# A change to a kernel

A Trainium2 kernel in Tile. Each change is traced through the code before it is run; then its result is given, and at the end why.

## The inputs

From the reference program:

~~~python
D_MODEL = 1024
BATCH = 1
SEQ = 2048
DEPTH = 1
ATT_HEADS = 16
ATT_KV_HEADS = 4
ATT_HEAD_DIM = 64
ATT_W = ATT_HEADS * ATT_HEAD_DIM
KV_W = ATT_KV_HEADS * ATT_HEAD_DIM
WINDOW = 128
BLOCK = 128
ROPE_THETA = 10000.0
SSD_HEADS = 8
SSD_HEAD_DIM = 64
SSD_W = SSD_HEADS * SSD_HEAD_DIM
SSD_GROUPS = 2
SSD_HPG = SSD_HEADS // SSD_GROUPS
SSD_STATE = 128
SSD_CONV = 5
CHUNK = 128
N_DIR = 2
XBC_W = SSD_W + 2 * SSD_GROUPS * SSD_STATE
MEM_LEN = 256
MEM_HEADS = 4
MEM_HEAD_DIM = 128
MEM_W = MEM_HEADS * MEM_HEAD_DIM
MIX_W = ATT_W + SSD_W + MEM_W
SPLIT_SIZES = (ATT_W, KV_W, KV_W, ATT_W, SSD_W, XBC_W, N_DIR * SSD_HEADS, MEM_W, MEM_W)
IN_W = ATT_W + 2 * KV_W + ATT_W + SSD_W + XBC_W + N_DIR * SSD_HEADS + 2 * MEM_W
EPS = 1e-6
kernel_name = "hymba_style_bidir_swa_ssd_memxattn_layer"
_drawn_inputs = setup_inputs
def setup_inputs(seed: int = 0) -> dict:
    key = jax.random.key(seed)
    ks = jax.random.split(key, 20)
    f32 = jnp.float32
    x = jax.random.normal(ks[0], (BATCH, SEQ, D_MODEL), f32)
    mem = jax.random.normal(ks[1], (BATCH, MEM_LEN, D_MODEL), f32)
    norm_mem_w = 1.0 + 0.02 * jax.random.normal(ks[2], (D_MODEL,), f32)
    norm_in_w = 1.0 + 0.02 * jax.random.normal(ks[3], (DEPTH, D_MODEL), f32)
    w_in = jax.random.normal(ks[4], (DEPTH, D_MODEL, IN_W), f32) * D_MODEL ** -0.5
    attn_sink = 0.5 * jax.random.normal(ks[5], (DEPTH, ATT_HEADS), f32)
    conv_w = jax.random.normal(ks[6], (DEPTH, SSD_CONV, XBC_W), f32) * SSD_CONV ** -0.5
    conv_b = 0.01 * jax.random.normal(ks[7], (DEPTH, XBC_W), f32)
    u = jax.random.uniform(ks[8], (DEPTH, N_DIR, SSD_HEADS), f32)
    dt0 = jnp.exp(u * (math.log(0.1) - math.log(0.001)) + math.log(0.001))
    dt_bias = dt0 + jnp.log(-jnp.expm1(-dt0))
    a_log = jnp.log(jax.random.uniform(ks[9], (DEPTH, N_DIR, SSD_HEADS), f32,
                                       minval=1.0, maxval=16.0))
    d_skip = 1.0 + 0.1 * jax.random.normal(ks[10], (DEPTH, SSD_HEADS), f32)
    ssd_norm_w = 1.0 + 0.02 * jax.random.normal(ks[11], (DEPTH, SSD_W), f32)
    w_mem_kv = jax.random.normal(ks[12], (DEPTH, D_MODEL, 2 * MEM_W), f32) * D_MODEL ** -0.5
    w_out = jax.random.normal(ks[13], (DEPTH, MIX_W, D_MODEL), f32) * MIX_W ** -0.5
    norm_out_w = 1.0 + 0.02 * jax.random.normal(ks[14], (D_MODEL,), f32)
    return {"x": x, "mem": mem, "norm_mem_w": norm_mem_w, "norm_in_w": norm_in_w,
            "w_in": w_in, "attn_sink": attn_sink, "conv_w": conv_w, "conv_b": conv_b,
            "dt_bias": dt_bias, "a_log": a_log, "d_skip": d_skip, "ssd_norm_w": ssd_norm_w,
            "w_mem_kv": w_mem_kv, "w_out": w_out, "norm_out_w": norm_out_w}
def setup_inputs(seed=0):
    import zlib
    import numpy as np
    out = dict(_drawn_inputs(seed))
    spreads = {}
    factors = {'norm_mem_w': 8.0,
     'norm_in_w': 4.575,
     'attn_sink': 8.0,
     'conv_b': 61.448,
     'd_skip': 28.024,
     'ssd_norm_w': 51.672,
     'norm_out_w': 8.258}
    for name, (base, spread) in spreads.items():
        noise = np.random.default_rng([zlib.crc32(name.encode()), seed]).standard_normal(out[name].shape)
        drawn = base * np.exp(spread * noise) if base else spread * noise
        out[name] = jnp.asarray(drawn.astype(out[name].dtype))
    for name, factor in factors.items():
        out[name] = (out[name] * factor).astype(out[name].dtype)
    return out
~~~

## The kernel

This version passes the check below. Parts that the changes do not touch are left out, as marked.

~~~python
from contextlib import ExitStack
import numpy as np
import concourse.bass as bass
import concourse.tile as tile
from concourse import mybir
from concourse.masks import make_identity
from concourse._compat import with_exitstack
F32 = mybir.dt.float32
F32R = mybir.dt.float32r
AF = mybir.ActivationFunctionType
ALU = mybir.AluOpType
PSUM = bass.MemoryType.PSUM
DRAM = bass.MemoryType.DRAM
P = 128
L = 2048
D = 1024
KT = D // P
NB = L // P
CH = 512
NPER = L // CH
NG = 4
NV = 272
MEM = 256
XW = CH + P
EPS = 1e-6
NEG = -1.0e30
WO1 = 9
WO_K = (0, 1, 2, 3, 12, 13, 14, 15, 8, 9, 10, 11, 4, 5, 6, 7)
T_K, T_XBC, T_Z, T_QM, T_GM = 16, 18, 26, 30, 34
def as32(ap):
    return ap.bitcast(F32)
def as32r(ap):
    return ap.bitcast(F32R)
@with_exitstack
def layer(ctx: ExitStack, tc: tile.TileContext, a: dict):
    nc = tc.nc
    def pool(name, bufs=1, space=None, stack=ctx, side="left"):
        kw = {} if space is None else {"space": space}
        return stack.enter_context(tc.tile_pool(name=name, bufs=bufs, side=side,
                                                reuse_waits="pool" if space == DRAM else "tile", **kw))
    const = pool("const")
    dram = pool("dram", space=DRAM)
# ... lines 43 to 46 left out
    sp = pool("sp")
    rx = ExitStack()
    st_ = pool("st_", stack=rx, side="right")
    wsp = pool("wsp", 3)
    wx = ExitStack()
    xhl = pool("xhl", 8, stack=wx)
    misc = pool("misc", 1, stack=wx)
    k_d = dram.tile([2, P, 2, L], F32, name="k_d")
    q_d = [dram.tile([2, P, 2, CH], F32, name=f"q_d{i}") for i in range(2)]
    xn_d = dram.tile([KT, P, L], F32, name="xn_d")
    xbc_d = dram.tile([8, P, L], F32, name="xbc_d")
    z_d = dram.tile([4, P, L], F32, name="z_d")
    y_d = dram.tile([4, P, L], F32, name="y_d")
    st_d = dram.tile([NB, 2, P, 512], F32, name="st_d")
    hb_d = dram.tile([NB, P, 512], F32, name="hb_d")
    f_d = dram.tile([NB * 16, P], F32, name="f_d")
    ef_d = dram.tile([NB * 16, P], F32, name="ef_d")
    mk_d = dram.tile([4, P, 2 * MEM], F32, name="mk_d")
    v_d = dram.tile([NB, P, 256], F32, name="v_d")
    mv_d = dram.tile([2, 2, P, 512], F32, name="mv_d")
    xr_d = dram.tile([NB, P, D], F32, name="xr_d")
    mix_d = dram.tile([16, P, L], F32, name="mix_d")
    turn = {"s": 0, "t": 0, "o": 0}
    until = {"s": [0.0] * 2, "t": [0.0] * 2, "o": [0.0]}
    def bank(pl, name):
        if name in turn:
            until[name][turn[name] % len(until[name])] = clock[0] + 3.0
            turn[name] += 1
        return pl.tile([P, 512], F32, name=name)
    def slot(name, n=1):
        while True:
            u = until[name]
            t = max(u[(turn[name] + i) % len(u)] for i in range(n))
            if t <= clock[0]:
                return
            yield max(t - clock[0], 0.1)
    def reads(name, us, back=1):
        u = until[name]
        u[(turn[name] - back) % len(u)] = clock[0] + us
    tc_order = ctx.enter_context(tc.manual_schedule(engines={mybir.EngineType.PE}))
    clock = [0.0]
    queues = {"att": [], "mem": [], "ssd": [], "inc": [], "fwd": []}
    limits = {"att": 3, "mem": 1, "ssd": 1, "inc": 1, "fwd": 1}
    active = {k: [] for k in queues}
    held = {"pm": 8, "pt": 3, "kst": 2}
    class Task:
        def __init__(self, gen):
            self.gen, self.ready, self.done = gen, 0.0, False
    def spawn(kind, gen):
        t = Task(gen)
        queues[kind].append(t)
        return t
    def advance(kind, t):
        try:
            t.ready = next(t.gen) + clock[0]
        except StopIteration:
            t.done = True
            active[kind].remove(t)
    def tick():
        for kind, q in queues.items():
            for t in list(active[kind]):
                if t.ready <= clock[0]:
                    advance(kind, t)
            while q and len(active[kind]) < limits[kind]:
                t = q.pop(0)
                active[kind].append(t)
                advance(kind, t)
    def idle(until):
        while clock[0] < until:
            tick()
            later = [t.ready for ts in active.values() for t in ts if t.ready > clock[0]]
            now = any(t.ready <= clock[0] for ts in active.values() for t in ts)
            if not now:
                clock[0] = min(later + [until])
    def need(*tasks):
        while not all(t.done for t in tasks):
            idle(clock[0] + 0.1)
    def main(gen):
        while True:
            try:
                next(gen)
            except StopIteration as e:
                return e.value
            tick()
    def take(what, n):
        while held[what] < n:
            yield 0.5
        held[what] -= n
    def mm(out, lhsT, rhs, start, stop):
        n = rhs.free_size()
        if rhs.dtype == F32R:
            clock[0] += 0.212 if n <= 160 else max(n, 256) * 0.000422
        else:
            clock[0] += max(n, 128) * 0.00167 * (0.5 if lhsT.free_size() <= 64 else 1.0)
        nc.tensor.matmul(out, lhsT=lhsT, rhs=rhs, start=start, stop=stop)
    def tr(out, in_):
        clock[0] += 0.11
        nc.tensor.transpose(out, in_, ident)
    def split3(out, pairs, start=True, stop=True):
        n = len(pairs)
        for i, (sh, sl, mh, ml) in enumerate(pairs):
            mm(out, sh, mh, start and i == 0, False)
            mm(out, sh, ml, False, False)
            mm(out, sl, mh, False, stop and i == n - 1)
            if i % 2:
                yield
    def split(hi, lo, x, eng=None):
        nc.scalar.copy(hi, x)
        (eng or nc.vector).tensor_tensor(lo, x, as32(hi), ALU.subtract)
    def load_w(src):
        n = src.shape[-1]
        with tc.high_priority(offset=400):
            ws = wsp.tile([P, D], F32, name="ws", bufs=2)
            nc.sync.dma_start(ws[:, :n], src)
            wh = wsp.tile([P, D], F32R, name="wh")
            wl = wsp.tile([P, D], F32R, name="wl")
            split(wh[:, :n], wl[:, :n], ws[:, :n])
        return wh, wl
    def proj(w, xs, o, n):
        ps = bank(ps_pj, "pj")
        yield from split3(ps[:, :n], [(w[0][:, k * P:(k + 1) * P], w[1][:, k * P:(k + 1) * P], xs[0][k][:, o:o + n],
                            xs[1][k][:, o:o + n]) for k in range(KT)])
        return ps[:, :n]
    def projs(parts, xs, n):
        pss = [bank(ps_pj, "pj") for _ in parts]
        for k in range(KT):
            for ps, (w, o) in zip(pss, parts):
                yield from split3(ps[:, :n], [(w[0][:, k * P:(k + 1) * P], w[1][:, k * P:(k + 1) * P],
                                               xs[0][k][:, o:o + n], xs[1][k][:, o:o + n])], k == 0, k == KT - 1)
            yield
        return [ps[:, :n] for ps in pss]
    def gate(ps, out):
        th = misc.tile([P, XW], F32, name="th", bufs=2)
        n = ps.shape[-1]
        nc.scalar.activation(th[:, :n], ps, AF.Tanh, scale=0.5)
        nc.vector.scalar_tensor_tensor(out, th[:, :n], 1.0, ps, ALU.add, ALU.mult)
    def rope(pa, pb, tab):
        n = tab.shape[-1]
        small = 2 * n <= XW
        def half(name):
            if small:
                return misc.tile([P, XW], F32, name="xp", bufs=4)[:, :2 * n].rearrange("p (j t) -> p j t", j=2)
            return misc.tile([P, 2, CH], F32, name=name)[:, :, :n]
# ... lines 190 to 193 left out
        hi = as32r(half("rt1"))
        split(hi, as32r(t), t)
        return hi, as32r(t)
    ident = const.tile([P, P], F32, name="ident")
    make_identity(nc, ident)
    ones = const.tile([P, P], F32, name="ones")
    nc.vector.memset(ones, 1.0)
    tri_le = const.tile([P, P], F32, name="tri_le")
    nc.gpsimd.affine_select(tri_le, ones, pattern=[[1, P]], compare_op=ALU.is_ge, fill=0.0,
                            base=0, channel_multiplier=-1)
    tri_ge = const.tile([P, P], F32, name="tri_ge")
    nc.gpsimd.affine_select(tri_ge, ones, pattern=[[-1, P]], compare_op=ALU.is_ge, fill=0.0,
                            base=0, channel_multiplier=1)
    band = const.tile([P, 3 * P], F32, name="band")
# ... lines 208 to 212 left out
    neghalf = const.tile([P, 8], F32, name="neghalf")
    nc.vector.memset(neghalf, -0.5)
    nw = const.tile([P, KT], F32, name="nw")
    nwm = const.tile([P, KT], F32, name="nwm")
    cw = const.tile([P, 8, 5], F32, name="cw")
    cb = const.tile([P, 8], F32, name="cb")
    dsk = const.tile([P, 4], F32, name="dsk")
    snw = const.tile([P, 4], F32, name="snw")
    sink = const.tile([P, 16], F32, name="sink")
    sink8 = const.tile([P, 16], F32, name="sink8")
    dtb = const.tile([P, 16], F32, name="dtb")
    aneg = const.tile([P, 16], F32, name="aneg")
    dcy = const.tile([P, NB, 2, 8], F32, name="dcy")
    head = const.tile([P, 8, 4], F32, name="head")
# ... lines 227 to 239 left out
    def rstd_cols(src, nblk):
        ss = misc.tile([P, 8], F32, name="ss", bufs=2)
        s2 = misc.tile([P, 2, 8], F32, name="s2")
        for b in range(nblk):
            for j in range(2):
                xn = misc.tile([P, XW], F32, name="cu", bufs=3)[:, :CH]
                nc.sync.dma_start(xn, src[b * P:(b + 1) * P, j * CH:(j + 1) * CH])
                nc.scalar.activation(xn, xn, AF.Square, accum_out=s2[:, j, b:b + 1])
        nc.vector.tensor_tensor(ss[:, :nblk], s2[:, 0, :nblk], s2[:, 1, :nblk], ALU.add)
        nc.vector.tensor_scalar(ss[:, :nblk], ss[:, :nblk], 1.0 / D, EPS, ALU.mult, ALU.add)
        nc.gpsimd.tensor_tensor(ss[:, :nblk], ss[:, :nblk], neghalf[:, :nblk], ALU.pow)
        return ss
    def diag(cols, n):
        dg = misc.tile([P, XW], F32, name="th", bufs=2)
        for b in range(n):
            nc.vector.tensor_scalar(dg[:, b * P:(b + 1) * P], ident, cols[:, b:b + 1], None, ALU.mult)
        return dg
    def rows_bc(dg, n, out):
        for b in range(0, n, 4):
            m = min(4, n - b) * P
            ps = bank(ps_s, "s")
            mm(ps[:, :m], ones, dg[:, b * P:b * P + m], True, True)
            nc.scalar.copy(out[:, b * P:b * P + m], ps[:, :m])
    def window(c):
        s = max(CH * c - P, 0)
        e = L if c == NPER - 1 else CH * (c + 1) - P
        return s, e
    def cols_x(c):
        s, _ = window(c)
        w = CH * (c + 1) - s
        return rstd_cols(a["x"][s:s + w, :], w // P)
    def diag_x(c, cols):
        return diag(cols, (CH * (c + 1) - window(c)[0]) // P)
    def rows_x(c, dg):
        w = CH * (c + 1) - window(c)[0]
        rb = misc.tile([P, XW], F32, name="cu", bufs=3)
        rows_bc(dg, w // P, rb)
        return rb
    def norm_x(c, rb):
        s, _ = window(c)
        w = CH * (c + 1) - s
        for kt in range(KT):
            x32 = misc.tile([P, XW], F32, name="xp", bufs=4)[:, :w]
            nc.sync.dma_start(x32, a["xT"][kt * P:(kt + 1) * P, s:s + w])
            nc.vector.scalar_tensor_tensor(x32, x32, nw[:, kt:kt + 1], rb[:, :w], ALU.mult, ALU.mult)
            nc.sync.dma_start(xn_d[kt, :, s:s + w], x32)
    def prep_x(c, rb=None, raw=None):
        s, _ = window(c)
        w = CH * (c + 1) - s
        hs, ls = [], []
        for kt in range(KT):
            x32 = misc.tile([P, XW], F32, name="xp", bufs=4)[:, :w]
            if raw is None:
                nc.sync.dma_start(x32, xn_d[kt, :, s:s + w])
            else:
                nc.vector.scalar_tensor_tensor(x32, raw[kt], nw[:, kt:kt + 1], rb[:, :w], ALU.mult, ALU.mult)
            xh = xhl.tile([P, XW], F32R, name="xh")
            xl = xhl.tile([P, XW], F32R, name="xl")
            split(xh[:, :w], xl[:, :w], x32)
            hs.append(xh)
            ls.append(xl)
        return hs, ls
    def tables(t0, n):
        tab = misc.tile([P, 3, CH], F32, name="tab")[:, :, :n]
        nc.sync.dma_start(tab, a["trig"][:, :, t0:t0 + n])
        return tab
    dts = {}
    def keys(c, xs):
        s, e = window(c)
        wa, wb = load_w(a["w_in"][T_K]), load_w(a["w_in"][T_K + 1])
        n = e - s if e - s <= CH else (e - s) // 2
        pas = yield from projs([(wa, o) for o in range(0, e - s, n)], xs, n)
        for o, pa in zip(range(0, e - s, n), pas):
            tab = tables(s + o, n)
            pb = yield from proj(wb, xs, o, n)
            for w, t in enumerate(rope(pa, pb, tab)):
                nc.sync.dma_start(k_d[w, :, :, s + o:s + o + n], as32(t))
    def values(c, xs):
        s, e = window(c)
        nb = (e - s) // P
        if "task" in dts:
            need(dts["task"])
        wv = [load_w(a["w_v"][:, j * NV:min(j + 3, KT) * NV]) for j in (0, 3, 6)]
        raw = misc.tile([P, 5, 16], F32, name="dtraw")[:, :nb]
        for b in range(nb):
            ps = bank(ps_pj, "pj")
            tl = slice(b * P, (b + 1) * P)
            yield from split3(ps[:, :NV], [(xs[0][k][:, tl], xs[1][k][:, tl], wv[k // 3][0][:, (k % 3) * NV:(k % 3 + 1) * NV],
                                 wv[k // 3][1][:, (k % 3) * NV:(k % 3 + 1) * NV]) for k in range(KT)])
            if b % 2 == 0:
                m = min(2, nb - b)
                v = misc.tile([P, XW], F32, name="cu", bufs=3)[:, :m * 256].rearrange("p (m d) -> p m d", m=m)
            nc.scalar.mul(v[:, b % 2], ps[:, :256], 0.5)
            if b % 2 == m - 1:
                nc.sync.dma_start(v_d[s // P + b - m + 1:s // P + b + 1].rearrange("b p d -> p b d"), v)
            nc.scalar.copy(raw[:, b, :], ps[:, 256:NV])
        dts["task"] = spawn("ssd", steps(s, nb, raw))
    def steps(s, nb, raw):
        yield 1.0
        dt, fc, win = (sp.tile([P, 5, 2, 8], F32, name=nm, bufs=3)[:, :nb] for nm in ("dt", "fc", "win"))
        for b in range(nb):
            dts[s // P + b] = (dt[:, b], fc[:, b], win[:, b])
        q = misc.tile([P, 5, 16], F32, name="dq")[:, :nb]
# ... lines 343 to 380 left out
        fr = misc.tile([P, 2, 2 * P], F32, name="gm")[:, :, :P]
# ... lines 382 to 386 left out
    def conv(c, xs, i):
        s, e = window(c)
        w = e - s
        wt = load_w(a["w_in"][T_XBC + i])
        raw = misc.tile([P, XW + 6], F32, name="raw", bufs=2)
        n = w if w <= CH else w // 2
        for o in range(0, w, n):
            ps = yield from proj(wt, xs, o, n)
            nc.scalar.copy(raw[:, 2 + o:2 + o + n], ps)
        if e == L:
            nc.vector.memset(raw[:, 2 + w:4 + w], 0.0)
        else:
            nc.vector.tensor_copy(raw[:, 2 + w:6 + w], head[:, i])
        o0, o1 = (s + 2 if s else 0), min(e + 2, L)
        if s:
            nc.vector.tensor_copy(head[:, i], raw[:, 2:6])
        else:
            nc.vector.memset(raw[:, 0:2], 0.0)
        cnt, r0 = o1 - o0, o0 - s
        u = misc.tile([P, XW], F32, name="cu", bufs=3)[:, :cnt]
        th = misc.tile([P, XW], F32, name="th", bufs=2)[:, :cnt]
        nc.scalar.activation(u, raw[:, r0:r0 + cnt], AF.Identity, bias=cb[:, i:i + 1], scale=cw[:, i, 0:1])
        for k in range(1, 5):
            nc.vector.scalar_tensor_tensor(u, raw[:, r0 + k:r0 + k + cnt], cw[:, i, k:k + 1], u, ALU.mult, ALU.add)
        nc.scalar.activation(th, u, AF.Tanh)
        nc.vector.scalar_tensor_tensor(u, th, 1.0, u, ALU.add, ALU.mult)
        nc.sync.dma_start(xbc_d[i, :, o0:o1], u)
    def z_gate(c, xs, i):
        w = load_w(a["w_in"][T_Z + i])
        zt = misc.tile([P, CH], F32, name="gm")
        ps = yield from proj(w, xs, CH * c - window(c)[0], CH)
        gate(ps, zt)
        nc.sync.dma_start(z_d[i, :, CH * c:CH * (c + 1)], zt)
    def heads(c, xs, g, tab):
        qo = CH * c - window(c)[0]
        wa, wb = load_w(a["w_in"][4 * g]), load_w(a["w_in"][4 * g + 1])
        pa = yield from proj(wa, xs, qo, CH)
        pb = yield from proj(wb, xs, qo, CH)
        qs = ap_.tile([P, 4, CH], F32R, name="qs", bufs=2)
        for w, t in enumerate(rope(pa, pb, tab)):
            nc.sync.dma_start(q_d[g % 2][w], as32(t))
            nc.sync.dma_start(as32(qs)[w * 64:(w + 1) * 64], q_d[g % 2][w].rearrange("(r p) j t -> (p j) r t", r=4))
        gt = ap_.tile([P, 2, CH], F32, name="gt", bufs=2)
        for u in range(2):
            ps = yield from proj(load_w(a["w_in"][4 * g + 2 + u]), xs, qo, CH)
            gate(ps, gt[:, u])
        kv = {}
        return [spawn("att", attention(c, g, i, qs, gt, kv)) for i in range(4 * c, 4 * c + 4)]
    def attention(c, g, i, qs, gt, kv):
        lo, hi = max(4 * c - 1, 0), min(4 * c + 4, NB - 1)
# ... lines 437 to 442 left out
        if i == 4 * c:
            yield from take("kst", 1)
            kst = [ap_.tile([P, 6 * P], F32R, name=nm, bufs=2) for nm in ("khh", "kll")]
# ... lines 446 to 449 left out
            vg = ap_.tile([P, 6, 64], F32, name="vg", bufs=2)
# ... lines 451 to 457 left out
        pm = ap_.tile([P, 4, 3 * P + 4], F32, name="pm", bufs=2)
        mx = ap_.tile([P, 4], F32, name="mx", bufs=3)
        den = ap_.tile([P, 4], F32, name="den", bufs=3)
# ... lines 461 to 483 left out
        pts = [ap_.tile([P, 512], F32, name="pt", bufs=3) for _ in range(nk)]
# ... lines 485 to 504 left out
        ao = ap_.tile([P, 2, P], F32, name="ao", bufs=2)
# ... lines 506 to 508 left out
    def carry(st, c, d):
        s = sp.tile([P, 512], F32, name="carry")
        nc.sync.dma_start(s, st_d[c, d])
        new = sp.tile([P, 512], F32, name="state", bufs=2)
        dec = dcy[:, c, d, :].unsqueeze(2).broadcast_to([P, 8, 64])
        nc.gpsimd.tensor_tensor(new.rearrange("p (r e) -> p r e", r=8), st.rearrange("p (r e) -> p r e", r=8),
                                dec, ALU.mult)
        nc.gpsimd.tensor_tensor(new, new, s, ALU.add)
        return new
    def ssd_load(c, g):
        dt, fc, win = dts[c]
        xc = sp.tile([P, 4, P], F32, name="xc", bufs=2)
        nc.sync.dma_start(xc, xbc_d[4 * g:4 * g + 4, :, c * P:(c + 1) * P].rearrange("j p t -> p j t"))
        fb = sp.tile([P, 2, 4, P], F32, name="fb", bufs=1)
        nc.sync.dma_start(fb, f_d[c * 16:(c + 1) * 16].rearrange("(d h) t -> d h t", d=2)[:, 4 * g:4 * g + 4, :]
                          .partition_broadcast(P))
        ee = sp.tile([P, 4, P], F32, name="b0")
        for r in range(4):
            hd = slice(4 * g + r, 4 * g + r + 1)
            nc.scalar.activation(ee[:, r], fb[:, 0, r], AF.Identity, bias=fc[:, 0, hd])
            nc.vector.scalar_tensor_tensor(ee[:, r], fb[:, 1, r], fc[:, 1, hd], ee[:, r], ALU.add, ALU.min)
        nc.scalar.activation(ee, ee, AF.Exp)
        return xc, ee
    def ssd_local(blocks):
        parts = [(c, g) for c in blocks for g in range(2)]
        nxt = ssd_load(*parts[0])
        yield 12.0
        for i, (c, g) in enumerate(parts):
            dt, fc, win = dts[c]
            if c == NB - 1 and g == 0:
                state["b"] = sp.tile([P, 512], F32, name="state", bufs=2)
                nc.vector.memset(state["b"], 0.0)
            xc, ee = nxt
            yield from slot("t")
            tt = bank(ps_t, "t")
            for j in range(3):
                tr(tt[:, j * P:(j + 1) * P], xc[:, j])
            reads("t", 1.3)
            nat = sp.tile([P, 3 * P], F32, name="nat", bufs=1)
            nc.scalar.copy(nat, tt[:, :3 * P])
            yield from slot("s")
            pc = bank(ps_s, "s")
            mm(pc[:, :P], xc[:, 2], xc[:, 3], True, True)
            reads("s", 1.5)
            cbm = sp.tile([P, 2, P], F32, name="cbm")
            nc.vector.tensor_tensor(cbm[:, 0], pc[:, :P], tri_le, ALU.mult)
            nc.vector.tensor_tensor(cbm[:, 1], pc[:, :P], tri_ge, ALU.mult)
            gg = sp.tile([P, 4, P], F32, name="b1")
            for r in range(4):
                hd = slice(4 * g + r, 4 * g + r + 1)
                nc.vector.tensor_scalar(gg[:, r], cbm[:, 0], dt[:, 0, hd], None, ALU.mult)
                nc.vector.scalar_tensor_tensor(gg[:, r], cbm[:, 1], dt[:, 1, hd], gg[:, r], ALU.mult, ALU.add)
            nc.gpsimd.tensor_tensor(gg, gg, ee, ALU.mult)
            xd = sp.tile([P, 2, 4, 64], F32, name="b2")
            for d in range(2):
                nc.gpsimd.tensor_tensor(xd[:, d], nat[:, 0:256].rearrange("p (r e) -> p r e", r=4),
                                        win[:, d, 4 * g:4 * g + 4].unsqueeze(2).broadcast_to([P, 4, 64]), ALU.mult)
            if i + 1 < len(parts):
                nxt = ssd_load(*parts[i + 1])
            yield 14.0
            yield from slot("o")
            py = bank(ps_o, "o")
            for pr in range(2):
                for u in range(2):
                    r = 2 * pr + u
                    mm(py[u * 64:(u + 1) * 64, pr * P:(pr + 1) * P], nat[:, r * 64:(r + 1) * 64], gg[:, r], True, True)
            reads("o", 1.6)
            yo = sp.tile([P, 2, P], F32, name="yo")
            for pr in range(2):
                nc.vector.scalar_tensor_tensor(yo[:, pr], xc[:, pr], dsk[:, 2 * g + pr:2 * g + pr + 1],
                                               py[:, pr * P:(pr + 1) * P], ALU.mult, ALU.add)
            nc.sync.dma_start(y_d[2 * g:2 * g + 2, :, c * P:(c + 1) * P].rearrange("j p t -> p j t"), yo)
            yield from slot("s")
            pst = bank(ps_s, "s")
            mm(pst, nat[:, 256:384], xd.rearrange("p d r e -> p (d r e)"), True, True)
            reads("s", 1.4)
            so = sp.tile([P, 2, 256], F32, name="carry")
            nc.scalar.copy(so, pst.rearrange("p (d c) -> p d c", d=2))
            nc.sync.dma_start(st_d[c, :, :, g * 256:(g + 1) * 256].rearrange("d p c -> p d c"), so)
            if g:
                nc.sync.dma_start(hb_d[c], state["b"])
                if c:
                    state["b"] = carry(state["b"], c, 1)
    def mem_project(c, xs, hd):
        qo = CH * c - window(c)[0]
        wq = load_w(a["w_in"][T_QM + hd])
        wg = load_w(a["w_in"][T_GM + hd])
        pq, pg = yield from projs([(wq, qo), (wg, qo)], xs, CH)
        qh = misc.tile([P, CH], F32R, name="qh")
        ql = misc.tile([P, CH], F32R, name="ql")
        nc.scalar.copy(qh, pq)
        nc.vector.tensor_tensor(ql, pq, as32(qh), ALU.subtract)
        gm = misc.tile([P, CH], F32, name="gmm")
        gate(pg, gm)
        mkt = misc.tile([P, 2 * MEM], F32R, name="mkt")
        nc.sync.dma_start(as32(mkt), mk_d[hd])
        mvt = misc.tile([P, 2, 2, P], F32R, name="mvt")
        nc.sync.dma_start(as32(mvt), mv_d[:, :, :, hd * P:(hd + 1) * P].rearrange("u m p d -> p u m d"))
        return spawn("mem", mem_attention(c, hd, qh, ql, gm, mkt, mvt))
    def mem_attention(c, hd, qh, ql, gm, mkt, mvt):
        yield 11.0
        pms = []
        for half in range(2):
# ... lines 612 to 618 left out
            mx = misc.tile([P, 2], F32, name="mmx", bufs=3)
            nc.vector.tensor_reduce(mx, ss.rearrange("p (j m) -> p j m", j=2), mybir.AxisListType.X, ALU.max)
            nc.vector.tensor_scalar(mx, mx, -(128.0 ** -0.5), None, ALU.mult)
            pm = misc.tile([P, 2, MEM], F32, name="mpm", bufs=2)
            den = misc.tile([P, 2], F32, name="mden", bufs=3)
# ... lines 624 to 634 left out
        for m in range(2):
# ... lines 636 to 639 left out
            hi = ap_.tile([P, 512], F32R, name="pt", bufs=3)
            nc.scalar.copy(hi, tt)
            pts.append((tt, hi))
        for m, (tt, hi) in enumerate(pts):
            lo = misc.tile([P, 512], F32R, name="mpm", bufs=2)
            nc.vector.tensor_tensor(lo, tt, as32(hi), ALU.subtract)
            pts[m] = tt, hi, lo
        yield 3.0
        yield from slot("o")
        oo = bank(ps_o, "o")
        for _ in split3(oo, [(mvt[:, 0, m], mvt[:, 1, m], pts[m][1], pts[m][2]) for m in range(2)]):
# ... lines 651 to 653 left out
        nc.vector.tensor_tensor(gm, oo, gm, ALU.mult)
        nc.sync.dma_start(mix_d[12 + hd, :, c * CH:(c + 1) * CH], gm)
    def incoming(c):
        if c == 0:
            state["f"] = sp.tile([P, 512], F32, name="state", bufs=2)
            nc.vector.memset(state["f"], 0.0)
        tl = slice(c * P, (c + 1) * P)
        cc = sp.tile([P, 2, P], F32, name="cbm")
        nc.sync.dma_start(cc, xbc_d.rearrange("(g j) p t -> p g j t", g=2)[:, :, 3, tl])
        hbt = sp.tile([P, 512], F32, name="b2")
        nc.sync.dma_start(hbt, hb_d[c])
        ef = sp.tile([P, 2, 4, P], F32, name="fb", bufs=1)
# ... lines 666 to 668 left out
        yield 7.0
        for d, st_ in enumerate((state["f"], hbt)):
            yield from slot("s")
            py = bank(ps_s, "s")
# ... lines 673 to 676 left out
            if d == 0:
                yield 0.6
        nc.gpsimd.tensor_tensor(ef[:, 0], ef[:, 0], ef[:, 1], ALU.add)
        if c < NB - 1:
            state["f"] = carry(state["f"], c, 0)
        inc[c] = ef
    inc = {}
    def forward(c):
        if c == 0:
            while not ssd_t.done:
                yield 1.0
            spawn("inc", incoming(0))
        tl = slice(c * P, (c + 1) * P)
        yy = sp.tile([P, 4, P], F32, name="b0")
        nc.sync.dma_start(yy, y_d[:, :, tl].rearrange("j p t -> p j t"))
        zz = sp.tile([P, 4, P], F32, name="b1")
        nc.sync.dma_start(zz, z_d[:, :, tl].rearrange("j p t -> p j t"))
        while c not in inc:
            yield 1.0
        nc.gpsimd.tensor_tensor(yy, yy, inc[c][:, 0], ALU.add)
        spawn("inc", incoming(c + 1)) if c < NB - 1 else None
        nc.gpsimd.tensor_tensor(yy, yy, zz, ALU.mult)
        nc.scalar.activation(zz, yy, AF.Square)
        zv = zz.rearrange("p (g j) t -> p g j t", g=2)
        nc.vector.tensor_tensor(zv[:, :, 0], zv[:, :, 0], zv[:, :, 1], ALU.add)
        yield 11.0
        yield from slot("t")
        pn = bank(ps_t, "t")
        for g in range(2):
            mm(pn[:, g:g + 1], zv[:, g, 0], ones[:, 0:1], True, True)
        reads("t", 1.0)
        rn = sp.tile([P, 2], F32, name="rn", bufs=2)
        nc.vector.tensor_scalar(rn, pn[:, :2], 1.0 / 256.0, 4.0 * EPS, ALU.mult, ALU.add)
        nc.gpsimd.tensor_tensor(rn, rn, neghalf[:, :2], ALU.pow)
        dg = sp.tile([P, 2, P], F32, name="yo")
        for g in range(2):
            nc.vector.tensor_scalar(dg[:, g], ident, rn[:, g:g + 1], None, ALU.mult)
        yield 5.5
        yield from slot("t")
        pn = bank(ps_t, "t")
        mm(pn[:, :2 * P], ones, dg.rearrange("p g t -> p (g t)"), True, True)
        reads("t", 2.0)
        for j in range(4):
            nc.vector.scalar_tensor_tensor(yy[:, j], yy[:, j], snw[:, j:j + 1], pn[:, (j // 2) * P:(j // 2 + 1) * P],
                                           ALU.mult, ALU.mult)
        nc.sync.dma_start(mix_d[8:12, :, tl].rearrange("j p t -> p j t"), yy)
    nc.sync.dma_start(nwm, a["nw_mem"])
    memh = st_.tile([P, KT, MEM], F32R, name="memh")
    meml = st_.tile([P, KT, MEM], F32R, name="meml")
    ms = [st_.tile([P, 4, MEM], F32, name="ms", bufs=2) for _ in range(2)]
# ... lines 727 to 733 left out
    xraw = [st_.tile([P, XW], F32, name="xraw", bufs=KT) for _ in range(KT)]
    with tc.high_priority(offset=0):
        for k in range(KT):
            nc.sync.dma_start(xraw[k], a["xT"][k * P:(k + 1) * P, x0:])
    msq = st_.tile([P, 4, MEM], F32, name="msq")
# ... lines 739 to 744 left out
    mh, ml = ([t[:, k] for k in range(KT)] for t in (memh, meml))
    mrow = misc.tile([P, MEM], F32, name="gm")
    vcol = const.tile([P, 2], F32, name="vcol")
    def rstd_sq(sq, nblk):
        pn = bank(ps_t, "t")
        for b in range(nblk):
            mm(pn[:, b:b + 1], sq[:, b * P:(b + 1) * P], ones[:, 0:1], True, True)
        ss = misc.tile([P, 8], F32, name="ss", bufs=2)
        with tc.high_priority(offset=300):
            nc.vector.tensor_scalar(ss[:, :nblk], pn[:, :nblk], 1.0 / D, EPS, ALU.mult, ALU.add)
            nc.gpsimd.tensor_tensor(ss[:, :nblk], ss[:, :nblk], neghalf[:, :nblk], ALU.pow)
        return ss
    def mem_keys(hd, w):
        ps = bank(ps_pj, "pj")
        yield from split3(ps[:, :MEM], [(w[0][:, k * P:(k + 1) * P], w[1][:, k * P:(k + 1) * P], mh[k], ml[k])
                                        for k in range(KT)])
        return ps[:, :MEM]
    def mem_keys_out(hd, ps):
        mk = st_.tile([P, 2 * MEM], F32R, name="mk", bufs=2)
        kf = st_.tile([P, MEM], F32, name="kf")
        nc.vector.tensor_tensor(kf, ps, mrow, ALU.mult)
        split(mk[:, :MEM], mk[:, MEM:], kf)
        nc.sync.dma_start(mk_d[hd], as32(mk))
# ... lines 768 to 772 left out
    xsq = misc.tile([P, XW + 6], F32, name="raw", bufs=2)[:, :XW]
    for k in range(KT):
        sq = xsq if k == 0 else misc.tile([P, XW], F32, name="th", bufs=2)
# ... lines 776 to 779 left out
    def mem_values(k2, w=None):
        wh, wl = w or load_w(a["w_mv"][k2])
        for m in range(2):
            yield from split3(pss[m], [(mh[2 * k2 + j][:, m * P:(m + 1) * P], ml[2 * k2 + j][:, m * P:(m + 1) * P],
                                        wh[:, j * 512:(j + 1) * 512], wl[:, j * 512:(j + 1) * 512])
                                       for j in range(2)], start=k2 == 0, stop=k2 == 3)
# ... lines 786 to 795 left out
    rb = st_.tile([P, XW], F32, name="rb")
    with tc.high_priority(offset=200):
# ... lines 798 to 803 left out
    for m in range(2):
        mv = msq[:, 2 * m:2 * m + 2].rearrange("p j t -> p (j t)")
        mvs = [st_.tile([P, 512], F32R, name="mk", bufs=2) for _ in range(2)]
# ... lines 807 to 813 left out
    ap_ = pool("ap_", stack=rx, side="right")
    att = {}
    mem_t = None
    fwd = []
    for c in range(NPER - 1, -1, -1):
        if c < NPER - 1:
# ... lines 820 to 822 left out
        for g in range(NG):
            if c and g == 1:
                cols = cols_x(c - 1)
            if c and g == 2:
                dg = diag_x(c - 1, cols)
            if g >= 2:
                need(*att[c, g - 2])
            elif c < NPER - 1:
                need(*att[c + 1, g + 2])
            if c == 0:
                need(mem_t)
                mem_t = main(mem_project(c, xs, g))
            att[c, g] = main(heads(c, xs, g, tab))
            if c and g == 2:
                norm_x(c - 1, rows_x(c - 1, dg))
            for i in range(2 * g, 2 * g + 2) if c else ((0, 1, 2, 3, 4), (5, 6, 7), (), ())[g]:
                main(conv(c, xs, i))
                if i == 7:
                    ssd_t = spawn("ssd", ssd_local(range(4 * c + 3, 4 * c - 1, -1)))
            for i in (g,) if c else ((), (0,), (1,), (2, 3))[g]:
                main(z_gate(c, xs, i))
            if c:
                if mem_t is not None:
                    need(mem_t)
                mem_t = main(mem_project(c, xs, g))
        if c == 0:
            fwd = [spawn("fwd", forward(b)) for b in range(NB)]
        if c:
            with tc.high_priority(offset=200):
                xs = prep_x(c - 1)
    need(mem_t)
    woh, wol = {}, {}
    for k in WO_K[:3]:
        woh[k], wol[k] = load_w(a["w_out"][k * P:(k + 1) * P, :])
    wx.close()
    fp = pool("fp")
    wo = pool("wo")
    def load_wo(pl, k):
        ws = wsp.tile([P, D], F32, name="ws", bufs=2) if k % 2 else fp.tile([P, D], F32, name="xr", bufs=2)
        nc.sync.dma_start(ws, a["w_out"][k * P:(k + 1) * P, :])
        wol[k] = pl.tile([P, D], F32R, name=f"wol{k}")
        woh[k] = pl.tile([P, D], F32R, name=f"woh{k}")
        split(woh[k], wol[k], ws, nc.vector)
    for k in WO_K[3:WO1]:
        load_wo(wo, k)
    nwo = fp.tile([P, D], F32, name="nwo")
    nc.sync.dma_start(nwo, a["nw_out"].partition_broadcast(P))
    def rest_wo():
        rx.close()
        wo2 = pool("wo2", side="right")
        for k in WO_K[WO1:]:
            load_wo(wo2, k)
    def mixed(c, qs):
        mh, ml = {}, {}
        for q in qs:
            lo = fp.tile([P, 4, P], F32R, name="mxl", bufs=6)
            nc.sync.dma_start(as32(lo), mix_d[4 * q:4 * q + 4, :, c * P:(c + 1) * P].rearrange("j p t -> p j t"))
            hi = fp.tile([P, 4, P], F32R, name="mxh", bufs=5)
            split(hi, lo, as32(lo))
            for j in range(4):
                mh[4 * q + j], ml[4 * q + j] = hi[:, j], lo[:, j]
        return mh, ml
    def products(pf, mh, ml, order, first, last):
        for j, (n_, k) in enumerate(order):
            cs = slice(n_ * 512, (n_ + 1) * 512)
            yield from split3(pf[n_], [(mh[k], ml[k], woh[k][:, cs], wol[k][:, cs])], k == first, k == last)
            if j % 2:
                yield
            if k == last:
                yield n_
    def early(c):
        pf = [bank(ps_pj, "pj") for _ in range(2)]
        mh, ml = mixed(c, (0, 3))
        xr = fp.tile([P, D], F32, name="xr", bufs=2)
        nc.sync.dma_start(xr, a["x"][c * P:(c + 1) * P, :])
        order = [(n_, k) for k in mh for n_ in range(2)]
        if begun:
            order.sort(key=lambda v: v[0])
        for n_ in products(pf, mh, ml, order, WO_K[0], WO_K[7]):
            if n_ is not None:
                cs = slice(n_ * 512, (n_ + 1) * 512)
                nc.vector.tensor_tensor(xr[:, cs], pf[n_], xr[:, cs], ALU.add)
            yield
        nc.sync.dma_start(xr_d[c], xr)
        begun.add(c)
    begun = set()
    def out_block(c):
        tl = slice(c * P, (c + 1) * P)
        pf = [bank(ps_pj, "pj") for _ in range(2)]
        for qs in (((2, 1),) if c in begun else ((0, 3), (2, 1))):
# ... lines 913 to 915 left out
            if qs[0] == 0 or c in begun:
                xr = fp.tile([P, D], F32, name="xr", bufs=2)
# ... lines 918 to 926 left out
        sq = fp.tile([P, 512], mybir.dt.bfloat16, name="sq")
        s2 = fp.tile([P, 2], F32, name="s2", bufs=2)
        rs = fp.tile([P, 1], F32, name="rs", bufs=2)
# ... lines 930 to 935 left out
        for n_ in range(2):
            cs = slice(n_ * 512, (n_ + 1) * 512)
            nc.vector.scalar_tensor_tensor(xr[:, cs], xr[:, cs], rs, nwo[:, cs], ALU.mult, ALU.mult)
            nc.sync.dma_start(a["out"][tl, cs], xr[:, cs])
    last = NB - 1
    while not all(t.done for ts in att.values() for t in ts):
        if last < 4:
            need(*[t for ts in att.values() for t in ts])
        else:
            main(early(last))
            last -= 1
    rest_wo()
    while last > 3 and not fwd[1].done:
        main(early(last))
        last -= 1
    for c in range(NB):
        main(out_block(c))
def _columns():
    r32, r64, r128 = np.arange(32), np.arange(64), np.arange(128)
    tiles = []
    for g in range(4):
        for o in (0, 32):
# ... lines 958 to 968 left out
def prepare(x, mem, norm_mem_w, norm_in_w, w_in, attn_sink, conv_w, conv_b, dt_bias, a_log, d_skip, ssd_norm_w,
            w_mem_kv, w_out, norm_out_w):
    f = lambda v: np.ascontiguousarray(np.asarray(v))
    x0, mem0, wi, wm, wo = (np.asarray(v)[0] for v in (x, mem, w_in, w_mem_kv, w_out))
    tiles = _columns()
    ktp = lambda w: w.reshape(-1, P, w.shape[-1]).transpose(1, 0, 2)
    rows = np.concatenate([4 * g * 64 + np.concatenate([(j * 64) + np.arange(64), (j + 2) * 64 + np.arange(64)])
                           for g in range(4) for j in range(2)] + [np.arange(1024, 2048)])
# ... lines 977 to 981 left out
    tbl = lambda fn: f(np.tile(fn(ang.astype(np.float64)).astype(np.float32).T, (4, 1)))
# ... lines 983 to 1001 left out
def kernel(**inputs):
# ... lines 1003 to 1007 left out
    for name, arr in arrays.items():
        feed[f"in_{name}_dram"] = arr
        args[name] = nc.dram_tensor(f"in_{name}_dram", arr.shape, mybir.dt.from_np(arr.dtype), kind="ExternalInput").ap()
    args["out"] = nc.dram_tensor("out_0_dram", (L, D), F32, kind="ExternalOutput").ap()
# ... lines 1012 to 1016 left out
~~~

## The check

Each version is built for the chip and then run in the instruction-level simulator with its race detector on. The run must end, and the outputs must be finite and agree with the reference within bounds. A version can fail by a data race, a semaphore race, a deadlock, NaN or inf, wrong values, a read of memory that it has not written, or a refusal by the build. The simulator fills memory that was never written with NaN and refuses most reads of bytes that still belong to an earlier tile. Tile gives a tile its slot at its first write; tiles of one tag take their slots in the order in which the code first writes them, while other ready work may be reordered; a deadlock over slots is found when the kernel is built.

## Change 1, to the kernel above

~~~diff
--- before.py
+++ after.py
@@ -85,8 +85,8 @@
         u[(turn[name] - back) % len(u)] = clock[0] + us
     tc_order = ctx.enter_context(tc.manual_schedule(engines={mybir.EngineType.PE}))
     clock = [0.0]
-    queues = {"att": [], "mem": [], "ssd": [], "inc": [], "fwd": []}
-    limits = {"att": 3, "mem": 1, "ssd": 1, "inc": 1, "fwd": 1}
+    queues = {"att": [], "mem": [], "ssd": [], "inc": [], "fwd": [], "io": []}
+    limits = {"att": 3, "mem": 1, "ssd": 1, "inc": 1, "fwd": 1, "io": 1}
     active = {k: [] for k in queues}
     held = {"pm": 8, "pt": 3, "kst": 2}
     class Task:
@@ -142,6 +142,7 @@
     def tr(out, in_):
         clock[0] += 0.11
         nc.tensor.transpose(out, in_, ident)
+    pin = tc.keep_in_program_order
     def split3(out, pairs, start=True, stop=True):
         n = len(pairs)
         for i, (sh, sl, mh, ml) in enumerate(pairs):
@@ -237,18 +238,30 @@
         nc.sync.dma_start(snw, a["ssd_norm"])
         nc.sync.dma_start(sink, a["sink"].partition_broadcast(P))
         nc.vector.tensor_scalar(sink8, sink, 8.0, None, ALU.mult)
-    def rstd_cols(src, nblk):
+    def cols_x(c, out):
+        s, _ = window(c)
+        nblk = (CH * (c + 1) - s) // P
         ss = misc.tile([P, 8], F32, name="ss", bufs=2)
         s2 = misc.tile([P, 2, 8], F32, name="s2")
-        for b in range(nblk):
-            for j in range(2):
-                xn = misc.tile([P, XW], F32, name="cu", bufs=3)[:, :CH]
-                nc.sync.dma_start(xn, src[b * P:(b + 1) * P, j * CH:(j + 1) * CH])
-                nc.scalar.activation(xn, xn, AF.Square, accum_out=s2[:, j, b:b + 1])
+        jobs = [(b, j) for b in range(nblk) for j in range(2)]
+        tiles = []
+        def load():
+            if len(tiles) < len(jobs):
+                b, j = jobs[len(tiles)]
+                xn = misc.tile([P, XW], F32, name="xp", bufs=4)[:, :CH]
+                nc.sync.dma_start(xn, a["x"][s + b * P:s + (b + 1) * P, j * CH:(j + 1) * CH])
+                tiles.append(xn)
+        for _ in range(3):
+            load()
+        yield 8.0
+        for i, (b, j) in enumerate(jobs):
+            pin(nc.scalar.activation(tiles[i], tiles[i], AF.Square, accum_out=s2[:, j, b:b + 1]))
+            load()
+            yield 3.0
         nc.vector.tensor_tensor(ss[:, :nblk], s2[:, 0, :nblk], s2[:, 1, :nblk], ALU.add)
         nc.vector.tensor_scalar(ss[:, :nblk], ss[:, :nblk], 1.0 / D, EPS, ALU.mult, ALU.add)
         nc.gpsimd.tensor_tensor(ss[:, :nblk], ss[:, :nblk], neghalf[:, :nblk], ALU.pow)
-        return ss
+        out["cols"] = ss
     def diag(cols, n):
         dg = misc.tile([P, XW], F32, name="th", bufs=2)
         for b in range(n):
@@ -264,10 +277,6 @@
         s = max(CH * c - P, 0)
         e = L if c == NPER - 1 else CH * (c + 1) - P
         return s, e
-    def cols_x(c):
-        s, _ = window(c)
-        w = CH * (c + 1) - s
-        return rstd_cols(a["x"][s:s + w, :], w // P)
     def diag_x(c, cols):
         return diag(cols, (CH * (c + 1) - window(c)[0]) // P)
     def rows_x(c, dg):
@@ -275,14 +284,28 @@
         rb = misc.tile([P, XW], F32, name="cu", bufs=3)
         rows_bc(dg, w // P, rb)
         return rb
-    def norm_x(c, rb):
+    def norm_x(c, out):
         s, _ = window(c)
         w = CH * (c + 1) - s
+        tiles = []
+        def load():
+            if len(tiles) < KT:
+                x32 = misc.tile([P, XW], F32, name="xp", bufs=4)[:, :w]
+                nc.sync.dma_start(x32, a["xT"][len(tiles) * P:(len(tiles) + 1) * P, s:s + w])
+                tiles.append(x32)
+        for _ in range(4):
+            load()
+        yield 8.0
+        while "rows" not in out:
+            yield 1.0
         for kt in range(KT):
-            x32 = misc.tile([P, XW], F32, name="xp", bufs=4)[:, :w]
-            nc.sync.dma_start(x32, a["xT"][kt * P:(kt + 1) * P, s:s + w])
-            nc.vector.scalar_tensor_tensor(x32, x32, nw[:, kt:kt + 1], rb[:, :w], ALU.mult, ALU.mult)
-            nc.sync.dma_start(xn_d[kt, :, s:s + w], x32)
+            if kt == 4:
+                yield 6.0
+            pin(nc.vector.scalar_tensor_tensor(tiles[kt], tiles[kt], nw[:, kt:kt + 1], out["rows"][:, :w],
+                                               ALU.mult, ALU.mult))
+            nc.sync.dma_start(xn_d[kt, :, s:s + w], tiles[kt])
+            load()
+            yield 2.0
     def prep_x(c, rb=None, raw=None):
         s, _ = window(c)
         w = CH * (c + 1) - s
@@ -522,13 +545,19 @@
         fb = sp.tile([P, 2, 4, P], F32, name="fb", bufs=1)
         nc.sync.dma_start(fb, f_d[c * 16:(c + 1) * 16].rearrange("(d h) t -> d h t", d=2)[:, 4 * g:4 * g + 4, :]
                           .partition_broadcast(P))
+        return xc, fb
+    def ssd_decay(c, g, fb):
+        dt, fc, win = dts[c]
         ee = sp.tile([P, 4, P], F32, name="b0")
         for r in range(4):
             hd = slice(4 * g + r, 4 * g + r + 1)
-            nc.scalar.activation(ee[:, r], fb[:, 0, r], AF.Identity, bias=fc[:, 0, hd])
-            nc.vector.scalar_tensor_tensor(ee[:, r], fb[:, 1, r], fc[:, 1, hd], ee[:, r], ALU.add, ALU.min)
+            i1 = nc.scalar.activation(ee[:, r], fb[:, 0, r], AF.Identity, bias=fc[:, 0, hd])
+            i2 = nc.vector.scalar_tensor_tensor(ee[:, r], fb[:, 1, r], fc[:, 1, hd], ee[:, r], ALU.add, ALU.min)
+            if r == 0:
+                pin(i1)
+                pin(i2)
         nc.scalar.activation(ee, ee, AF.Exp)
-        return xc, ee
+        return ee
     def ssd_local(blocks):
         parts = [(c, g) for c in blocks for g in range(2)]
         nxt = ssd_load(*parts[0])
@@ -538,7 +567,8 @@
             if c == NB - 1 and g == 0:
                 state["b"] = sp.tile([P, 512], F32, name="state", bufs=2)
                 nc.vector.memset(state["b"], 0.0)
-            xc, ee = nxt
+            xc, fb = nxt
+            ee = ssd_decay(c, g, fb)
             yield from slot("t")
             tt = bank(ps_t, "t")
             for j in range(3):
@@ -644,7 +674,7 @@
             lo = misc.tile([P, 512], F32R, name="mpm", bufs=2)
             nc.vector.tensor_tensor(lo, tt, as32(hi), ALU.subtract)
             pts[m] = tt, hi, lo
-        yield 3.0
+        yield 4.5
         yield from slot("o")
         oo = bank(ps_o, "o")
         for _ in split3(oo, [(mvt[:, 0, m], mvt[:, 1, m], pts[m][1], pts[m][2]) for m in range(2)]):
@@ -666,7 +696,7 @@
         ev = ef_d[c * 16:(c + 1) * 16].rearrange("(d q u) t -> u d q t", d=2, u=2)
         for u in range(2):
             nc.sync.dma_start(ef[u * 64:(u + 1) * 64], ev[u].partition_broadcast(64))
-        yield 7.0
+        yield 8.5
         for d, st_ in enumerate((state["f"], hbt)):
             yield from slot("s")
             py = bank(ps_s, "s")
@@ -699,7 +729,7 @@
         nc.scalar.activation(zz, yy, AF.Square)
         zv = zz.rearrange("p (g j) t -> p g j t", g=2)
         nc.vector.tensor_tensor(zv[:, :, 0], zv[:, :, 0], zv[:, :, 1], ALU.add)
-        yield 11.0
+        yield 13.0
         yield from slot("t")
         pn = bank(ps_t, "t")
         for g in range(2):
@@ -821,10 +851,13 @@
             main(values(c, xs))
         tab = tables(CH * c, CH)
         for g in range(NG):
-            if c and g == 1:
-                cols = cols_x(c - 1)
+            if c and g == 0:
+                ahead = {}
+                cols_t = spawn("io", cols_x(c - 1, ahead))
             if c and g == 2:
-                dg = diag_x(c - 1, cols)
+                need(cols_t)
+                dg = diag_x(c - 1, ahead["cols"])
+                norm_t = spawn("io", norm_x(c - 1, ahead))
             if g >= 2:
                 need(*att[c, g - 2])
             elif c < NPER - 1:
@@ -834,7 +867,7 @@
                 mem_t = main(mem_project(c, xs, g))
             att[c, g] = main(heads(c, xs, g, tab))
             if c and g == 2:
-                norm_x(c - 1, rows_x(c - 1, dg))
+                ahead["rows"] = rows_x(c - 1, dg)
             for i in range(2 * g, 2 * g + 2) if c else ((0, 1, 2, 3, 4), (5, 6, 7), (), ())[g]:
                 main(conv(c, xs, i))
                 if i == 7:
@@ -848,17 +881,29 @@
         if c == 0:
             fwd = [spawn("fwd", forward(b)) for b in range(NB)]
         if c:
+            need(norm_t)
             with tc.high_priority(offset=200):
                 xs = prep_x(c - 1)
     need(mem_t)
     woh, wol = {}, {}
     for k in WO_K[:3]:
         woh[k], wol[k] = load_w(a["w_out"][k * P:(k + 1) * P, :])
+    def mixed_tiles(c, qs, los, his):
+        mh, ml = {}, {}
+        for q, lo, hi in zip(qs, los, his):
+            nc.sync.dma_start(as32(lo), mix_d[4 * q:4 * q + 4, :, c * P:(c + 1) * P].rearrange("j p t -> p j t"))
+            split(hi, lo, as32(lo))
+            for j in range(4):
+                mh[4 * q + j], ml[4 * q + j] = hi[:, j], lo[:, j]
+        return mh, ml
+    first = [wsp.tile([P, D], F32R, name="ws", bufs=2).rearrange("p (u j t) -> p u j t", u=2, j=4) for _ in range(2)]
+    first = mixed_tiles(NB - 1, (0, 3), *([t[:, 0], t[:, 1]] for t in first))
     wx.close()
     fp = pool("fp")
     wo = pool("wo")
+    idle(clock[0] + 3.0)
     def load_wo(pl, k):
-        ws = wsp.tile([P, D], F32, name="ws", bufs=2) if k % 2 else fp.tile([P, D], F32, name="xr", bufs=2)
+        ws = wsp.tile([P, D], F32, name="ws", bufs=2) if k % 2 and k > 3 else fp.tile([P, D], F32, name="xr", bufs=2)
         nc.sync.dma_start(ws, a["w_out"][k * P:(k + 1) * P, :])
         wol[k] = pl.tile([P, D], F32R, name=f"wol{k}")
         woh[k] = pl.tile([P, D], F32R, name=f"woh{k}")
@@ -873,15 +918,8 @@
         for k in WO_K[WO1:]:
             load_wo(wo2, k)
     def mixed(c, qs):
-        mh, ml = {}, {}
-        for q in qs:
-            lo = fp.tile([P, 4, P], F32R, name="mxl", bufs=6)
-            nc.sync.dma_start(as32(lo), mix_d[4 * q:4 * q + 4, :, c * P:(c + 1) * P].rearrange("j p t -> p j t"))
-            hi = fp.tile([P, 4, P], F32R, name="mxh", bufs=5)
-            split(hi, lo, as32(lo))
-            for j in range(4):
-                mh[4 * q + j], ml[4 * q + j] = hi[:, j], lo[:, j]
-        return mh, ml
+        los, his = ([fp.tile([P, 4, P], F32R, name=nm, bufs=n) for _ in qs] for nm, n in (("mxl", 6), ("mxh", 5)))
+        return mixed_tiles(c, qs, los, his)
     def products(pf, mh, ml, order, first, last):
         for j, (n_, k) in enumerate(order):
             cs = slice(n_ * 512, (n_ + 1) * 512)
@@ -892,7 +930,7 @@
                 yield n_
     def early(c):
         pf = [bank(ps_pj, "pj") for _ in range(2)]
-        mh, ml = mixed(c, (0, 3))
+        mh, ml = mixed(c, (0, 3)) if begun else first
         xr = fp.tile([P, D], F32, name="xr", bufs=2)
         nc.sync.dma_start(xr, a["x"][c * P:(c + 1) * P, :])
         order = [(n_, k) for k in mh for n_ in range(2)]
~~~

### Trace

1. The diff, in order.
- `queues`/`limits`: a new kind `io`, limit 1.
- `pin = tc.keep_in_program_order`: an alias.
- `cols_x`: now a generator; its loads move from tag `cu` (3 slots) to `xp` (4 slots). It writes `s2`, `ss`, and the Squares are pinned.
- `norm_x`: a generator that loads four `xp` tiles early and reads `out["rows"]` (tag `cu`) over time. The multiplies are pinned.
- `ssd_load` is split; `ssd_decay` writes `ee` (`b0`) later and pins two instructions.
- Yields: 3.0 to 4.5, 7.0 to 8.5, 11.0 to 13.0.
- Main loop: spawns `io` tasks and waits with `need(cols_t)` and `need(norm_t)`.
- Tail: `mixed_tiles`; `first` takes two `ws` tiles (2 slots); `load_wo` takes `ws` only for odd k above 3; `mixed` is rebuilt; the first `early` uses `first`.

2. `cols_x` for c-1=2: s=896, the window is 640 wide, nblk=5, 10 jobs. Three loads go out. Trip 0 squares tile 0 and loads job 3; trip 6 squares tile 6 and loads job 9; trips 7 to 9 load nothing. At most three tiles are outstanding at a yield, against four `xp` slots. Could another `xp` user come between? `rope` uses `xp` only when `2 * n <= XW`. `heads` passes n=512, so 1024 > 640 and it does not. Keys at c=3 (n=320) do, but before the g loop starts the task. For c-1=0 the window is 512 wide and there are 8 jobs. Every `s2` column that the addition reads has an accumulator write.

3. Does `ahead["cols"]` exist when read? `need(cols_t)` runs before `diag_x`, and the generator sets it before it ends. The key is present.

4. `norm_x`: four loads fill `xp`. The task spins until `rows` appears; `rows_x` runs directly after `heads` at g=2 and needs no `xp`. At kt=0 tile 0 is multiplied and stored, then tile 4 is loaded into its slot. At kt=3 tile 7 is loaded; from kt=4 `load()` does nothing. Each reuse has its reader and store already emitted. `need(norm_t)` stands before `prep_x`, which reads `xn_d` and takes `xp`, so the stores precede the reads in the code.

5. Does the long life of `rb` in `cu` block a pinned multiply? The last multiply comes about 20 to 21 units after `rows`. The printed `cu` users after `rb` begin with conv 4, conv 5 and conv 6; the third may need the slot of `rb`. Before conv 6 the main stream runs two convs (about 6.5 each at c=3), one z projection (5.2), two memory projections (10.4) and four head projections (20.8), near 49 units. The reads of `rb` are emitted by then. Any use of `cu` in the omitted part of `steps` cannot be seen.

6. `dg` in `th` (2 slots) is followed by two gates in `heads`, so the second gate waits for the first gate's slot or for the matmul in `rows_x`. That matmul is the next TensorE work emitted after the gate, and it needs only `dg`, `ones` and an `s` bank. No pinned instruction lies between. This wait resolves.

7. `ssd_decay`: `fb` has one slot. Part i calls `ssd_decay(c, g, fb)` at its top and `ssd_load(*parts[i + 1])` later, so all reads of the old `fb` are emitted before the new write. `b0` is read by `gg`'s multiply before the next part rewrites it. For part 0 and part 7 the order is the same. Closed. The three longer yields alter only emission times; each is still followed by `slot`.

8. `mixed_tiles` with `first`: 1024 = 2*4*128, so the rearrange is exact. The star over the generator gives `los = [first0[:,0], first0[:,1]]` and `his = [first1[:,0], first1[:,1]]`. Each `lo` is loaded by DMA, copied to `hi` on ScalarE and reduced in place on VectorE. A tile is 1024 4-byte elements in both dtypes, so the slot size does not grow. Shapes and writers hold. GpSimd gets no PSUM operand anywhere in the diff.

9. Who holds the two `ws` slots? `load_w` for k=0, 1, 2 takes, say, A, B, A. `first0` then takes B and `first1` takes A. Their last readers are the matmuls in `early(15)`: `mh, ml = mixed(c, (0, 3)) if begun else first`. Keys are 0 to 3 and 12 to 15; `ml` lies in `first0`, `mh` in `first1`. A slot comes back only when every accessor of the whole tile is done.

10. `load_wo` over `WO_K[3:WO1]` = 3, 12, 13, 14, 15, 8. k=3 fails `k > 3` and takes `xr`. k=12 is even and takes `xr`. k=13 is odd and above 3, so it takes `wsp.tile([P, D], F32, name="ws", bufs=2)`: both slots are held, by `first0` and `first1`. k=14 takes `xr`; k=15 takes `ws` again, with the same holders.

11. Can `first0` be released before the k=13 load? Its readers include `split3(pf[n_], [(mh[k], ml[k], woh[k][:, cs], wol[k][:, cs])], ...)` with k=13. That product needs `woh[13]` and `wol[13]`, produced by `split(woh[k], wol[k], ws, nc.vector)` from the very `ws` tile that waits for slot B. The cycle is: load of w_out row block 13 waits for release of `first0` or `first1`; each release waits for the k=13 matmul; that matmul waits for the load. k=15 closes a second cycle in the same way. Reordering gives no escape: first writes of one tag keep code order, and the edges are data edges.

12. Is `early(15)` sure to be emitted? If attention is unfinished, the first loop calls it with `last` = 15. If attention is finished, the second loop calls it unless `fwd[1].done`. The forward tasks are spawned just before `need(mem_t)`, run one at a time, and each carries at least 13.0 + 5.5 units. The last memory task was spawned before about 31 units of projections in g=3, and the tail adds only `idle(clock[0] + 3.0)` afterwards. So `fwd[1]` is not expected to be done and `begun` is empty at the first call. `early(15)` uses `first`.

13. Formerly the mixed tiles came from `mxl` and `mxh` in `fp`, apart from `ws`, so the staging of 13 and 15 waited only for earlier splits. That separation is gone for the first block.

14. Weighing: the `io` tasks, the pins and the decay split show no fault in the printed lines. The `ws` cycle holds on every schedule that emits `early(15)`, and a slot cycle is met when the kernel is built, ahead of any simulated value. The forecast is a deadlock at `load_wo(wo, 13)`.

Verdict before the run: it deadlocks (chance of passing: 5 in 100).

### Result

The version deadlocked.

~~~text
DeadlockException: Deadlock detected!
Tile ws_14103 (needed by I-14104, InstDMACopy from kernel.py::907) is waiting for a slot of tag 'ws' (without tag= or offset=, a tile's tag is its name) of pool 'wsp' (bufs=2); all of that tag's slots are held by ws_14041, ws_14042.
Tile mxl_14787 (needed by I-14791, InstDMACopy from kernel.py::894) is waiting for a slot of tag 'mxl' (without tag= or offset=, a tile's tag is its name) of pool 'fp' (bufs=6); all of that tag's slots are held by mxl_14300, mxl_14301, mxl_14513, mxl_14514, mxl_14637, mxl_14638.
Tile mxh_14640 (needed by I-14645, InstTensorCopy from kernel.py::155) is waiting for a slot of tag 'mxh' (without tag= or offset=, a tile's tag is its name) of pool 'fp' (bufs=5); all of that tag's slots are held by mxh_14302, mxh_14303, mxh_14515, mxh_14516, mxh_14639.
Tile xr_14523 (needed by I-14524, InstDMACopy from kernel.py::935) is waiting for a slot of tag 'xr' (without tag= or offset=, a tile's tag is its name) of pool 'fp' (bufs=2); all of that tag's slots are held by xr_14131, xr_14310.
Tile fb_14631 (needed by I-14632, InstDMACopy from kernel.py::698) is waiting for a slot of tag 'fb' (without tag= or offset=, a tile's tag is its name) of pool 'sp' (bufs=1); all of that tag's slots are held by fb_14255.
Tile pm_14392 (needed by I-14395, InstTensorCopy from kernel.py::484) is waiting for a slot of tag 'pm' (without tag= or offset=, a tile's tag is its name) of pool 'ap_' (bufs=2); all of that tag's slots are held by pm_14083, pm_14281.
If the tiles on a line above must be live at the same time, raise bufs= for their tag or give some of them another tag.
  line 1050, in kernel: with tile.TileContext(nc, schedule_with_timeline_sim=True) as tc:
~~~

## Trying a fix

Steps 9 to 11 found this: ws_14103 is the k=13 staging tile, written by I-14104; ws_14041 and ws_14042 are the two tiles of `first`. The k=15 load would meet the same wait. Both must stage outside `ws`, because `early(15)` needs their weights.

~~~diff
--- before.py
+++ after.py
@@ -904,5 +904,5 @@
     idle(clock[0] + 3.0)
     def load_wo(pl, k):
-        ws = wsp.tile([P, D], F32, name="ws", bufs=2) if k % 2 and k > 3 else fp.tile([P, D], F32, name="xr", bufs=2)
+        ws = wsp.tile([P, D], F32, name="ws", bufs=2) if k % 2 and 3 < k < 12 else fp.tile([P, D], F32, name="xr", bufs=2)
         nc.sync.dma_start(ws, a["w_out"][k * P:(k + 1) * P, :])
         wol[k] = pl.tile([P, D], F32R, name=f"wol{k}")
~~~

Blocks 3, 12, 13, 14, 15 and 8 now stage through `xr`, whose two slots are freed by their splits. The remaining `ws` loads, 9, 11, 5 and 7, are not operands of `early(15)`, so they may wait for `first`. No tag or slot count changes, so space stays equal. The other five waits stand behind the stalled product. The remaining risk is a race or a wrong value that the build failure hid, perhaps in the left-out lines. Chance of passing: 84 in 100.

The patched version passed the check.

The run confirms that staging 13 and 15 in `xr` removes the deadlock and that nothing behind it fails the check; the patched version was not run on a chip. The patch cures the fault and keeps `first`. The six blocks of `WO_K[3:WO1]` now share two `xr` slots. "Both must stage outside `ws`" is too strong, because giving the `first` tiles slots of their own would also serve, if space allows.

## Why change 1 failed

Tile returns a slot only after every accessor of its tile, and a load that needs the slot cannot come before that. If one of those accessors itself needs what the load supplies, no order exists. In the earlier kernel `mxl` and `mxh` held the mixed tiles, so their matmuls held no `ws` slot, and the staging of 13 and 15 waited only for earlier splits.

On a chip. The build stops while the instructions are being ordered, so no program exists and nothing reaches a chip.

The trace in hindsight. Steps 9 to 11 decided it: the holders, the first `ws` request at 13, and the product that needs its split. The message does not print k, which follows from `k % 2 and k > 3`. Step 11's second cycle, through 15, is not reported separately; the patched version moves 15 off `ws` as well. Step 12's timing estimate, that `early(15)` is emitted before `fwd[1]` ends, rested partly on omitted generator lines; the deadlock bears out that the readers were emitted. Step 5 left open any `cu` use in the omitted lines of `steps`. The patched version keeps that code and passes, so no fault of that order stops its build or simulation.

To carry over. When a prefetched tile is moved into a staging tag, list all its accessors and check whether any of them needs data that is still to be staged through the same tag. If so, check that the tag has a slot for that staging while the prefetched tiles are still held.
